# A change to a kernel

A Trainium2 kernel in raw Bass. Each change is traced through the code before it is run; then its result is given, and at the end why.

## The inputs

From the reference program:

~~~python
D_MODEL = 1024
BATCH = 1
SEQ = 256
DEPTH = 1
PLE_DIM = 256
MIX_WIDTH = D_MODEL
HG_WIDTH = D_MODEL // 2
HG_HEADS = 4
HG_DK = HG_WIDTH // HG_HEADS
HG_DV = HG_WIDTH // HG_HEADS
HG_CHUNK = 64
SB_WIDTH = MIX_WIDTH - HG_WIDTH
SB_HEADS = 8
SB_DH = SB_WIDTH // SB_HEADS
SB_BLOCK = 128
D_FF = -(-8 * D_MODEL // (3 * 256)) * 256
IN_COLS = 4 * HG_WIDTH + 3 * SB_WIDTH
EPS = 1e-6
D_MIX = D_MODEL
D_LRU = D_MIX // 2
LRU_HEADS = 8
LRU_HEAD_DIM = D_LRU // LRU_HEADS
CONV_WIDTH = 4
LRU_C = 8.0
D_GLA = D_MIX - D_LRU
GLA_HEADS = 4
GLA_DV = D_GLA // GLA_HEADS
GLA_DK = GLA_DV // 2
GLA_GATE_RANK = 16
GLA_GATE_NORM = 16.0
GLA_CHUNK = 64
N_GROUPS = 4
EXPERTS_PER_GROUP = 8
N_EXPERTS = N_GROUPS * EXPERTS_PER_GROUP
TOP_K = 2
D_EXPERT = D_MODEL // 2
MOE_BLOCK = 256
D_IN_PROJ = 2 * D_LRU + 2 * GLA_HEADS * GLA_DK + 2 * D_GLA + GLA_GATE_RANK
_drawn_inputs = setup_inputs
def setup_inputs(seed=0):
    out = dict(first_inputs(seed))
    for name, value in second_inputs(seed + 1).items():
        if name != "x":
            out[name + "_2"] = value
    return out
def setup_inputs(seed=0):
    import zlib
    import numpy as np
    out = dict(_drawn_inputs(seed))
    spreads = {}
    factors = {'conv_b_2': 3.393,
     'lru_br_2': 23.312,
     'lru_bi_2': 7.56,
     'gla_ba_2': 8.0,
     'b_coarse_2': 28.581,
     'b_fine_2': 8.0}
    for name, (base, spread) in spreads.items():
        noise = np.random.default_rng([zlib.crc32(name.encode()), seed]).standard_normal(out[name].shape)
        drawn = base * np.exp(spread * noise) if base else spread * noise
        out[name] = __import__('jax').numpy.asarray(drawn.astype(out[name].dtype))
    for name, factor in factors.items():
        out[name] = (out[name] * factor).astype(out[name].dtype)
    return out
~~~

## The kernel

This version passes the check below. Parts that the changes do not touch are left out, as marked.

~~~python
from contextlib import ExitStack
import concourse.bass as bass
from concourse import mybir
F32 = mybir.dt.float32
F32R = mybir.dt.float32r
I32 = mybir.dt.int32
U32 = mybir.dt.uint32
ALU = mybir.AluOpType
ACT = mybir.ActivationFunctionType
AX = mybir.AxisListType
P = 128
EPS = 1e-6
# ... lines 13 to 15 left out
def build_program(nc, d, out):
    T, D = d["x"].shape[1:]
    KT = D // P
    TT = T // P
    D_FF = d["w_down"].shape[1]
    IN1 = d["w_in"].shape[2]
# ... lines 22 to 24 left out
    HT = HW // P
# ... lines 26 to 28 left out
    SCALE_SB = float(SB_DH) ** -0.5
# ... lines 30 to 43 left out
    CH = 2048
    assert (T, D, DE, NE) == (256, 1024, 512, 32) and HW == 512
    ctx = ExitStack()
    with ctx:
# ... lines 48 to 59 stand in the diff
                       (("wout1", D // 512), ("pgate", D // 512), ("wout2", D // 512))):
            group, rounds = layers[0][0], 0
            for layer, n in layers:
                for j in range(2):
                    shared[f"{layer}_full{j}"] = (f"{group}_slot{j}_full", 16 * rounds)
                    shared[f"{layer}_hi{j}"] = (f"{group}_slot{j}_hi", 2 * rounds)
                    shared[f"{layer}_lo{j}"] = (f"{group}_slot{j}_lo", 2 * rounds)
# ... lines 67 to 73 stand in the diff
                "dve": ["hid_ready", "yt_out0", "yt_out1", "byt_out0", "byt_out1"],
                "pe": ["down_done", "gu_free0", "gu_free1", "d_free0", "d_free1"]}
        for names in FREE.values():
            for name in names:
# ... lines 78 to 84 stand in the diff
                ("act_b", (("lam", 3), ("glr_out", 1), ("gv_out", 2), ("ga", 5), ("ge_ready", 4),
                           ("lgate_out", 8), ("lru_a", 1), ("lru_th", 1), ("gelu_tanh", 1),
# ... lines 87 to 93 stand in the diff
                ("dve_b", (("gs_ready", 2), ("lam_v", 3), ("conv", 16), ("ls_ready", 1),
                           ("b64_ready", 8), ("b256_ready", 2), ("la_ready", 4), ("gi_ready", 1),
                           ("gelu_a", 2), ("gelu_in", 1), ("a2_ready", 1), ("lru_m", 1),
                           ("gelu_y", 1), ("u_ready", 1), ("lru_h", 4), ("og_rinv", 2),
                           ("og_normed", 2), ("x2_ready", 8), ("cs_ready", 1), ("a_set", 1),
                           ("dm_ready", 1), ("h2lo", 4), ("tbl_ready", 2), ("psel_ready", 2), ("pw_ready", 2),
# ... lines 100 to 106 stand in the diff
                          ("gl_done", 6), ("og_done", 2), ("og_ss", 2), ("lgt_done", 1), ("lg_done", 1),
                          ("tok_done", 4), ("rank_done", 1), ("xtok_done", 4), ("xs_done", 8), ("pwt_done", 2),
                          ("pw_done", 1), ("yt_done", 8), ("comb_done", 4)))):
            done = 0
            for name, n in steps:
                shared[name] = (f"{engine}_steps", done)
                done += n
        sems = {}
        def sem(name):
            name, _ = shared.get(name, (name, 0))
            if name not in sems:
                sems[name] = ctx.enter_context(nc.semaphore(name))
            return sems[name]
# ... lines 120 to 125 left out
        slot = [Wlo[:, i * CH:(i + 1) * CH] for i in range(6)]
# ... lines 127 to 129 left out
        projR = sb("projR", [P, (IN1 // P) * T])
        R24, R24_r = with_float32r("R24", [P, 3 * KT * T])
        hT = sb("hT", [P, KT * T])
        mixin = sb("mixin", [P, KT * T])
# ... lines 134 to 140 left out
        uT = R24[:, 0:KT * T]
# ... lines 142 to 147 left out
        ident = sb("ident", [P, P])
        ones = sb("ones", [P, T])
# ... lines 150 to 156 left out
        epsc = sb("epsc", [P, 1])
        vrow = sb("vrow", [P, P])
        brow = sb("brow", [P, P])
# ... lines 160 to 163 left out
        VROWS = [("attn_pre_norm", KT), ("hg_lower_gamma", 2 * HT), ("hg_out_norm", HT),
# ... lines 165 to 172 left out
        NV = at
        def v(name, k=0):
            return vec[:, VO[name] + k:VO[name] + k + 1]
        bank = [ctx.enter_context(nc.psum_tensor(f"bank{i}", [P, 512], F32)) for i in range(8)]
        def tile(region, k, n=1):
            return region[:, k * T:(k + n) * T]
# ... lines 179 to 188 left out
        crep = sb("crep", [P, KT * 36])
        csil = sb("csil", [P, KT])
        cnow = crep[:, KT * 32:KT * 36]
        def upto(name, value=1):
            _, before = shared.get(name, (name, 0))
            return sem(name), value + before
        def signal_free(e, engine):
# ... lines 196 to 202 stand in the diff
        wout2 = ("wout2", d["w_out_2"][0], D // 256, (2, 3), (6, 7, 8, 9), (2, 3), SRC_LO)
        IN2_FULL = IN2 // 256 * 256
        HALF = CH // 2
        def sp_load(sp, layer, i, j):
            name, w, _, sl = layer[:4]
            sp.dma_start(slot[sl[j]].rearrange("p (k n) -> p k n", k=KT),
                         w.rearrange("(k p) n -> p k n", p=P)[:, :, bass.ds(i * 512 + j * 256, 256)]
                         ).then_inc(sem(f"{name}_full{j}"), 16)
        def sp_dense(sp, layer):
            name, n = layer[0], layer[2]
            for j in range(2):
                sp_load(sp, layer, 0, j)
# ... lines 215 to 218 left out
        def act_hi(act, layer, i, j):
            name, sl, parts = layer[0], layer[3], layer[4]
            act.wait_ge(*upto(f"{name}_full{j}", i * 16 + 16))
            for h in range(2):
                c = slice(h * HALF, (h + 1) * HALF)
                act.activation(slot_r[parts[2 * j]][:, c], slot[sl[j]][:, c], ACT.Copy
                               ).then_inc(sem(f"{name}_hi{j}"), 1)
        def dve_lo(dve, layer, i, j):
            name, sl, parts = layer[0], layer[3], layer[4]
            for h in range(2):
                c = slice(h * HALF, (h + 1) * HALF)
                dve.wait_ge(*upto(f"{name}_hi{j}", i * 2 + (h + 1)))
                dve.tensor_tensor(slot_r[parts[2 * j + 1]][:, c], slot[sl[j]][:, c],
                                  slot_r[parts[2 * j]][:, c].bitcast(F32), ALU.subtract
                                  ).then_inc(sem(f"{name}_lo{j}"), 1)
        def act_first(act, layer):
            for j in range(2):
                act_hi(act, layer, 0, j)
        def dve_first(dve, layer):
            for j in range(2):
                dve_lo(dve, layer, 0, j)
        def act_dense(act, layer, dst, func=ACT.Copy):
            name, n, bk = layer[0], layer[2], layer[5]
            def copy_out(i, j):
                act.activation(dst[:, bass.ds(i * 1024 + j * 512, 512)], bank[bk[j]][:, :], func
                               ).then_inc(sem(f"{name}_out{j}"), 1)
            with act.Fori(1, n // 2) as i:
                for j in range(2):
                    act.wait_ge(*upto(f"{name}_done{j}", i))
                    act_hi(act, layer, i, j)
                    copy_out(i - 1, j)
            for j in range(2):
                act.wait_ge(*upto(f"{name}_done{j}", n // 2))
                copy_out(n // 2 - 1, j)
        def dve_dense(dve, layer):
            with dve.Fori(1, layer[2] // 2) as i:
                for j in range(2):
                    dve_lo(dve, layer, i, j)
        def act_source(act, name, src, at, ready):
            for b in range(4):
                ready(b)
                act.activation(tile(R24_r[:, at[0]:at[0] + KT * T], 2 * b, 2), tile(src, 2 * b, 2),
                               ACT.Copy).then_inc(sem(f"{name}_src_hi"), 1)
        def dve_source(dve, name, src, at):
            for b in range(4):
                dve.wait_ge(*upto(f"{name}_src_hi", b + 1))
                dve.tensor_tensor(tile(R24_r[:, at[1]:at[1] + KT * T], 2 * b, 2),
                                  tile(src, 2 * b, 2),
                                  tile(R24_r[:, at[0]:at[0] + KT * T], 2 * b, 2).bitcast(F32),
                                  ALU.subtract).then_inc(sem(f"{name}_src_lo"), 1)
        def pe_chunk(pe, b, parts, at, name):
            w_hi, w_lo = slot_r[parts[0]], slot_r[parts[1]]
            x_hi, x_lo = (R24_r[:, a:a + KT * T] for a in at)
            for t in range(2):
                for k in range(KT):
                    c = slice(k * 256 + t * P, k * 256 + (t + 1) * P)
                    o = b[:, t * T:(t + 1) * T]
                    pe.matmul(o, w_hi[:, c], tile(x_hi, k), start=(k == 0), stop=False)
                    pe.matmul(o, w_hi[:, c], tile(x_lo, k), start=False, stop=False)
                    mm = pe.matmul(o, w_lo[:, c], tile(x_hi, k), start=False, stop=(k == KT - 1))
            mm.then_inc(sem(name), 1)
# ... lines 280 to 287 left out
        def rms_of(name):
            return rms[:, T:2 * T] if name == "nsb" else rms[:, 0:T]
        def act_norm(act, name, src, n, width, ready, layer=None):
            for b in range(n // 2):
                ready(b)
                act.activation(tile(sq, 2 * b, 2), tile(src, 2 * b, 2), ACT.Square
                               ).then_inc(sem(f"{name}_sq"), 1)
            if layer:
                act_first(act, layer)
            act.activation(small[:, 63:64], epsc[:, :], ACT.Sqrt).then_inc(sem("root_table"), 1)
            act.wait_ge(*upto(f"{name}_ss"))
            act.activation(rms_of(name), bank[7][:, 0:T], ACT.Sqrt, bias=epsc[:, :],
                           scale=1.0 / width).then_inc(sem(f"{name}_rms"), 1)
        def pe_norm(pe, name, n):
            for k in range(n):
                if k % 2 == 0:
                    pe.wait_ge(*upto(f"{name}_sq", k // 2 + 1))
                mm = pe.matmul(bank[7][:, 0:T], ones[:, 0:P], tile(sq, k),
                               start=(k == 0), stop=(k == n - 1))
            mm.then_inc(sem(f"{name}_ss"), 1)
        def dve_norm(dve, name, src, gain, dst, n):
            dve.wait_ge(*upto(f"{name}_rms"))
            dve.reciprocal(rms_of(name), rms_of(name)).then_inc(sem(f"{name}_rinv"), 1)
            dve.wait_ge(*upto(f"{name}_rinv"))
            for k in range(n):
                dve.scalar_tensor_tensor(out=tile(dst, k), in0=tile(src, k), scalar=gain(k),
                                         in1=rms_of(name), op0=ALU.mult, op1=ALU.mult
                                         ).then_inc(sem(f"{name}_out"), 1)
# ... lines 316 to 361 left out
        ed = [uT[:, 0:1024], uT[:, 1024:2048]]
# ... lines 363 to 367 left out
        def mod_row(b):
            return mixin[:, b * 512:(b + 1) * 512]
        block = ctx.enter_context(nc.Block())
        ffn_g = d["w_gate_up"][0].rearrange("(k p) n -> p k n", p=P)
        ffn_d = d["w_down"][0].rearrange("(k p) n -> p k n", p=P)
# ... lines 373 to 407 stand in the diff
            def ffn_load(i, first):
                if not first:
                    sp.wait_ge(*upto("gate_lo", i))
                sp.dma_start(slot[0].rearrange("p (k n) -> p k n", k=KT),
                             ffn_g[:, :, bass.ds(i * 256, 256)]).then_inc(sem("gate_full"), 16)
                if not first:
                    sp.wait_ge(*upto("up_lo", i))
                sp.dma_start(slot[1].rearrange("p (k n) -> p k n", k=KT),
                             ffn_g[:, :, bass.ds(i * 256 + D_FF, 256)]).then_inc(sem("up_full"), 16)
                if not first:
                    sp.wait_ge(*upto("down_lo", i))
                sp.dma_start(slot[4].rearrange("p (k n) -> p k n", k=2),
                             ffn_d[:, bass.ds(i * 2, 2), :]).then_inc(sem("down_full"), 16)
            ffn_load(0, True)
            with sp.Fori(1, NF) as i:
                ffn_load(i, False)
            sp.dma_start(slot[5].rearrange("p (k n) -> p k n", k=PLE // P),
# ... lines 425 to 427 left out
            sp.wait_ge(*upto("wout1_lo1", 4))
# ... lines 429 to 436 stand in the diff
                for r in range(2):
# ... lines 438 to 491 left out
        def _(pool):
            pool.memset(ones[:, :], 1.0).then_inc(sem("ones_set"), 1)
            pool.memset(ident[:, :], 0.0).then_inc(sem("c0"), 1)
            pool.memset(tri_ge[:, :], 1.0).then_inc(sem("c0"), 1)
            pool.memset(tri_lt[:, :], 1.0).then_inc(sem("c0"), 1)
            pool.memset(epsc[:, :], EPS).then_inc(sem("c0"), 1)
            pool.memset(negm[:, :], -1.0).then_inc(sem("c0"), 1)
            pool.memset(bigm[:, :], 0.0).then_inc(sem("c0"), 1)
            pool.memset(lmask[:, :, :], 0.0).then_inc(sem("c0"), 1)
            pool.wait_ge(*upto("c0", 7))
# ... lines 502 to 536 left out
                               pattern=[[-GLA_CHUNK, P // GLA_CHUNK], [0, GLA_CHUNK]],
                               channel_multiplier=1).then_inc(sem("c1"), 1)
# ... lines 539 to 549 stand in the diff
                pool.memset(z, 0.0).then_inc(sem("lv_zero"), 1)
            pool.wait_ge(*upto("q_ready"))
            pool.memset(S4[:, :], 0.0).then_inc(sem("lv_zero"), 1)
# ... lines 553 to 559 stand in the diff
                      allow_small_or_imprecise_dtypes=True).then_inc(sem("iotas"), 1)
            pool.iota(iotc[:, :], pattern=[[0, TT], [1, NG]], base=0, channel_multiplier=0,
# ... lines 562 to 582 left out
            for name, part, tiles in (("h1_ready", "npost_out", 2), ("h2_ready", "nfpost_out", 2),
                                      ("h3_ready", "ple_ready", 1)):
                for b in range(4):
                    pool.wait_ge(*upto(part, tiles * (b + 1)))
# ... lines 587 to 627 left out
        def _(act):
            signal_free(act, "act")
            act.dma_start(x_tok.rearrange("p (t n) -> p t n", t=TT),
                          d["x"][0].rearrange("(t p) n -> p t n", p=P)).then_inc(sem("x_in"), 16)
            for name, n in VROWS[1::2]:
                act.dma_start(vrow[VO[name]:VO[name] + n, :], vector_rows(name)
                              ).then_inc(sem("v_in"), 16)
            act.dma_start(brow[0:6 * KT, :], d["b_ada_2"].rearrange("a (k p) -> (a k) p", p=P)
# ... lines 636 to 662 stand in the diff
            act.activation(S4[:, :], tile(projR, 0, 4), ACT.Sigmoid).then_inc(sem("hg_sig"), 1)
            act.wait_ge(*upto("f_ready", 4))
            act.activation(tile(projR, 4, 4), tile(projR, 4, 4), ACT.Sigmoid, scale=-1.0
                           ).then_inc(sem("hg_sig"), 1)
            act.activation(G4[:, :], tile(projR, 12, 4), ACT.Sigmoid).then_inc(sem("hg_sig"), 1)
            act.activation(T4[:, :], T4[:, :], ACT.Ln).then_inc(sem("g_ready"), 1)
            for n, dst in enumerate((V4, SV4)):
                for t in range(TT):
                    act.wait_ge(*upto("vtok_done", n * TT + t + 1))
                    act.activation(dst[:, t * HW:(t + 1) * HW], bank[2 + t][:, :], ACT.Copy
                                   ).then_inc(sem("vtok_ready"), 1)
            for h in range(SB_HEADS):
                act.wait_ge(*upto("z_done", h + 1))
                act.activation(zb[:, h * 384:(h + 1) * 384], bank[h % 4][:, 0:384], ACT.Copy,
                               scale=SCALE_SB).then_inc(sem("z_out"), 1)
            for li in range(len(ALL_LEVELS)):
# ... lines 679 to 682 left out
                    act.activation(lb_, zb, ACT.Abs).then_inc(sem("sp"), 1)
                elif li == 2:
                    act.wait_ge(*upto("sp", 1))
                    act.activation(lb_, lb_, ACT.Exp, scale=-1.0).then_inc(sem("sp"), 1)
# ... lines 687 to 697 stand in the diff
                act.activation(zb[:, h * 384:(h + 1) * 384], zb[:, h * 384:(h + 1) * 384], ACT.Exp
                               ).then_inc(sem("a_ready"), 1)
            for b in range(2):
                act.wait_ge(*upto("ohg_done", b + 1))
                act.activation(tile(mixin, 2 * b, 2), bank[b][:, :], ACT.Copy
                               ).then_inc(sem("ohg_out"), 1)
            act_norm(act, "nhg", mixin, HT, HW, lambda b: act.wait_ge(*upto("ohg_out", b + 1)))
            for b in range(2):
                act.wait_ge(*upto("osb_done", b + 1))
                act.activation(tile(mixin, HT + 2 * b, 2), bank[2 + b][:, :], ACT.Copy
# ... lines 708 to 722 left out
            act.activation(slot_r[6], slot[0], ACT.Copy).then_inc(sem("gate_hi"), 1)
            act.wait_ge(*upto("up_full", 16))
            act.activation(slot_r[8], slot[1], ACT.Copy).then_inc(sem("up_hi"), 1)
            act_norm(act, "nffn", hT, KT, D, lambda b: act.wait_ge(*upto("h1_ready", b + 1)))
            act.wait_ge(*upto("wout1_out1", 2))
            act_source(act, "ffn", uT, SRC_HI, lambda b: act.wait_ge(*upto("nffn_out", 2 * b + 2)))
            def ffn_parts(i, last):
# ... lines 730 to 732 left out
                if not last:
                    act.wait_ge(*upto("gate_full", i * 16 + 32))
                    act.activation(slot_r[6], slot[0], ACT.Copy).then_inc(sem("gate_hi"), 1)
                act.wait_ge(*upto("down_full", i * 16 + 16))
                act.wait_ge(*upto("down_done", i))
                act.activation(slot_r[10], slot[4], ACT.Copy).then_inc(sem("down_hi"), 1)
                act.wait_ge(*upto("hid_ready", i + 1))
                act.activation(T4_r[:, 0:512], S4[:, 512:1024], ACT.Copy).then_inc(sem("hid_hi"), 1)
                if not last:
                    act.wait_ge(*upto("up_full", i * 16 + 32))
                    act.wait_ge(*upto("up_done", i + 1))
                    act.activation(slot_r[8], slot[1], ACT.Copy).then_inc(sem("up_hi"), 1)
# ... lines 745 to 751 left out
            act_norm(act, "nfpost", mixT, KT, D, lambda b: act.wait_ge(*upto("y_out", b + 1)),
# ... lines 753 to 757 left out
            act_source(act, "pgate", hT, SRC_LO, lambda b: act.wait_ge(*upto("h2_ready", b + 1)))
            act.wait_ge(*upto("vec_ready", 2))
# ... lines 760 to 762 left out
            act.activation(lru[:, 0:HT], lru[:, 0:HT], ACT.Exp, scale=-1.0).then_inc(sem("lam"), 1)
            act.wait_ge(*upto("lam", 2))
            act.activation(lru[:, 0:HT], lru[:, 0:HT], ACT.Ln, bias=1.0).then_inc(sem("lam"), 1)
            act_dense(act, pgate, mixT, ACT.Sigmoid)
            def shift(name, mod_tile):
                for k in range(KT):
                    act.wait_ge(*upto(f"{name}_out", k + 1))
                    act.activation(tile(uT, k), tile(uT, k), ACT.Identity,
                                   bias=modT[:, mod_tile + k:mod_tile + k + 1]
                                   ).then_inc(sem(f"{name}_shift"), 1)
            act_first(act, proj2)
            act_norm(act, "nmix2", hT, KT, D, lambda b: act.wait_ge(*upto("h3_ready", b + 1)))
# ... lines 775 to 779 left out
            act.activation(glr[:, :], bank[4][0:GATE_RANK, 0:T], ACT.Copy).then_inc(sem("glr_out"), 1)
# ... lines 781 to 787 left out
            for k in range(GLA_QT):
                act.activation(lsx[:, k * T:(k + 1) * T], bank[4][:, k * T:(k + 1) * T], ACT.Identity,
                               bias=v("gla_ba_2", k)).then_inc(sem("ga"), 1)
# ... lines 791 to 800 left out
            act.activation(e2[0], b64, ACT.Exp, scale=IG).then_inc(sem("ge_ready"), 1)
            act.activation(e2[1], b64, ACT.Exp, scale=-IG).then_inc(sem("ge_ready"), 1)
            for n in range(2):
                act.wait_ge(*upto("gd_ready", 2 * n + 2))
                act.activation(e2[n], e2[n], ACT.Exp, scale=IG).then_inc(sem("ge_ready"), 1)
            for n, (b0, dst, bias) in enumerate(((0, T4, "lru_br_2"), (2, G4, "lru_bi_2"))):
                act.wait_ge(*upto("lgate_done", n + 1))
                for k in range(HT):
                    act.activation(tile(dst, k), bank[b0 + k // 2][:, (k % 2) * T:(k % 2 + 1) * T],
                                   ACT.Sigmoid, bias=v(bias, k)).then_inc(sem("lgate_out"), 1)
            act.wait_ge(*upto("la_ready", HT))
            act.activation(A8, T4[:, :], ACT.Exp).then_inc(sem("lru_a"), 1)
            act.activation(th, T4[:, :], ACT.Tanh, scale=-1.0).then_inc(sem("lru_th"), 1)
            act.wait_ge(*upto("gelu_in"))
            act.activation(gel, gel, ACT.Tanh, scale=SQRT_2_OVER_PI).then_inc(sem("gelu_tanh"), 1)
            act.wait_ge(*upto("lru_m"))
            act.activation(th, th, ACT.Sqrt).then_inc(sem("lru_root"), 1)
            act.activation(tile(projR, 16, 4), tile(projR, 16, 4), ACT.Silu
                           ).then_inc(sem("gout_ready"), 1)
            for b in range(2):
# ... lines 821 to 823 left out
                act.activation(tile(XC, 2 * b, 2), bank[b][:, :], ACT.Copy).then_inc(sem("og_out"), 1)
# ... lines 825 to 829 left out
            for b in range(2):
                act.wait_ge(*upto("og_ss", b + 1))
                act.activation(rms[:, b * 512:(b + 1) * 512], bank[2 + b][:, :], ACT.Sqrt,
                               bias=epsc[:, :], scale=1.0 / P).then_inc(sem("og_rms"), 1)
# ... lines 834 to 836 left out
            act_norm(act, "nffn2", hT, KT, D, lambda b: act.wait_ge(*upto("x2_ready", 2 * b + 2)))
            shift("nffn2", 3 * KT)
            act.wait_ge(*upto("lgt_done"))
            act.activation(lgT, bank[0][0:NL, 0:T], ACT.Copy).then_inc(sem("lgt_out"), 1)
# ... lines 841 to 861 left out
            def window(par, name, count):
# ... lines 863 to 870 left out
                act.activation(yb, bank[4 + par][:, 0:256], ACT.Copy).then_inc(sem(f"{name}y_out{par}"), 1)
# ... lines 872 to 896 left out
            for n in range(8):
                act.wait_ge(*upto("yt_done", n + 1))
                act.activation(ystok[:, n * 512:(n + 1) * 512], bank[n][:, :], ACT.Copy
                               ).then_inc(sem("yt_out"), 1)
            for t in range(TT):
                act.wait_ge(*upto("x3_ready", t * 2 + 2))
                act.activation(R24[:, t * D:(t + 1) * D], x2tok[:, t * D:(t + 1) * D], ACT.Square,
                               accum_out=rs[:, 20 + t:21 + t]).then_inc(sem("fin_ss"), 1)
                act.wait_ge(*upto("fin_ss", t + 1))
                act.activation(rs[:, 22 + t:23 + t], rs[:, 20 + t:21 + t], ACT.Sqrt, bias=epsc[:, :],
                               scale=1.0 / D).then_inc(sem("fin_rms"), 1)
        @block.tensor
# ... lines 909 to 959 stand in the diff
                for t in range(TT):
                    if n:
                        pe.wait_ge(*upto("vtok_ready", t + 1))
                    for c in range(4):
                        mm = pe.transpose(bank[2 + t][:, c * P:(c + 1) * P],
                                          half(projR, first + c, t), ident[:, :])
                    mm.then_inc(sem("vtok_done"), 1)
            pe.wait_ge(*upto("vtok_ready", 2 * TT))
            for h in range(SB_HEADS):
# ... lines 969 to 971 left out
                q, k = tile(projR, 16 + h // 2)[r, :], tile(projR, 20 + h // 2)[r, :]
# ... lines 973 to 978 stand in the diff
                if li >= 2:
                    pe.wait_ge(*upto("lv_out", 2 * (li - 1)))
                for h in range(HG_HEADS):
                    b = bank[2 * (li % 2) + h // 2]
                    for t in range(TT):
# ... lines 984 to 986 left out
                        mm = pe.matmul(b[:, (h % 2) * T + t * P:(h % 2) * T + (t + 1) * P],
                                       kd[li % 2][:, h * T + kt * P:h * T + (kt + 1) * P],
# ... lines 989 to 994 stand in the diff
            for h in range(HG_HEADS):
                for t in range(TT):
# ... lines 997 to 1002 stand in the diff
                    mm = pe.transpose(bank[4 + b][:, c * P:(c + 1) * P],
                                      mod_row(b)[:, c * P:(c + 1) * P], ident[:, :])
                mm.then_inc(sem("mod_done"), 1)
            pe.wait_ge(*upto("const", 6))
            pe.wait_ge(*upto("mod_ready", ADA_B))
# ... lines 1008 to 1053 left out
            def down(i, first, last):
                pe.wait_ge(*upto("down_lo", i + 1))
                pe.wait_ge(*upto("hid_lo", i + 1))
                for k in range(2):
                    x_hi, x_lo = T4_r[:, k * T:(k + 1) * T], T4_r[:, 512 + k * T:512 + (k + 1) * T]
                    for m in range(KT):
                        o = bank[2 + m // 2][:, (m % 2) * T:(m % 2 + 1) * T]
                        c = slice(k * D + m * P, k * D + (m + 1) * P)
                        pe.matmul(o, slot_r[10][:, c], x_hi,
                                  start=(first and k == 0 and m % 2 == 0), stop=False,
                                  skip_group_check=True)
                        pe.matmul(o, slot_r[10][:, c], x_lo, start=False, stop=False,
                                  skip_group_check=True)
# ... lines 1067 to 1084 left out
            pe.wait_ge(*upto("pT_ready"))
# ... lines 1086 to 1293 left out
            for c in range(SLOTS // P):
                for b in range(2):
                    for k in range(4):
                        mm = pe.transpose(bank[2 * c + b][:, k * P:(k + 1) * P],
                                          ysT[:, 4 * b + k, c * P:(c + 1) * P], ident[:, :])
                    mm.then_inc(sem("yt_done"), 1)
            pe.wait_ge(*upto("yt_out", 8))
            for t in range(TT):
                for b in range(2):
                    for c in range(SLOTS // P):
                        mm = pe.matmul(bank[2 * t + b][:, :], PwT[:, c, t * P:(t + 1) * P],
                                       ystok[:, c * D + b * 512:c * D + (b + 1) * 512],
                                       start=(c == 0), stop=(c == SLOTS // P - 1))
                    mm.then_inc(sem("comb_done"), 1)
        @block.vector
# ... lines 1309 to 1318 stand in the diff
            dve.wait_ge(*upto("csil_ready"))
            dve.wait_ge(*upto("ones_set"))
# ... lines 1321 to 1329 stand in the diff
                dve.tensor_scalar(tile(T4, h), tile(T4, h), small[:, 8 + h:9 + h],
                                  small[:, 4 + h:5 + h], ALU.mult, ALU.add
                                  ).then_inc(sem("f_ready"), 1)
            dve.wait_ge(*upto("hg_sig", 2))
            dve.wait_ge(*upto("proj1_out0", IN1 // 512))
            dve.tensor_tensor(tile(projR, 0, 4), tile(projR, 0, 4), S4[:, :], ALU.mult
                              ).then_inc(sem("q_ready"), 1)
            dve.wait_ge(*upto("hg_sig", 4))
            for h in range(HT):
                dve.tensor_scalar(tile(projR, 4 + h), tile(projR, 4 + h), small[:, 8 + h:9 + h], None,
# ... lines 1340 to 1456 left out
            dve.wait_ge(*upto("mod_ready", ADA_B))
# ... lines 1458 to 1489 left out
            dve.scalar_tensor_tensor(out=ls, in0=ls, scalar=0.0, in1=lsx[:, 512:1024], op0=ALU.min,
                                     op1=ALU.subtract).then_inc(sem("ls_ready"), 1)
# ... lines 1492 to 1583 left out
            for b in range(2):
                dve.wait_ge(*upto("og_rms", b + 1))
                c = slice(b * 512, (b + 1) * 512)
                dve.reciprocal(rms[:, c], rms[:, c]).then_inc(sem("og_rinv"), 1)
# ... lines 1588 to 1652 left out
            dve.tensor_tensor(val(4), val(6), val(5), ALU.subtract).then_inc(sem("dm_ready"), 1)
            for b in range(4):
                dve.wait_ge(*upto("h2tok", b + 1))
                c = slice(b * 512, (b + 1) * 512)
                dve.tensor_tensor(h2_lo[:, c], bank[4 + b][:, :], h2_hi[:, c].bitcast(F32),
                                  ALU.subtract).then_inc(sem("h2lo"), 1)
# ... lines 1659 to 1708 left out
            with dve.Fori(0, NE // 2) as i:
                for par in range(2):
# ... lines 1711 to 1714 left out
                    with dve.If(count > 0):
                        hidden(par, "", i + 1)
                        last = i + 1 if par else i
                        dve.wait_ge(*upto(f"yt_out{1 - par}", last))
                        dve.wait_ge(*upto(f"byt_out{1 - par}", last * (NWIN - 1)))
# ... lines 1720 to 1747 left out
            for t in range(TT):
                dve.wait_ge(*upto("fin_rms", t + 1))
                dve.wait_ge(*upto("gfin_in", 16))
                dve.reciprocal(rs[:, 22 + t:23 + t], rs[:, 22 + t:23 + t]).then_inc(sem("fin_rinv"), 1)
# ... lines 1752 to 1778 left out
~~~

## The check

Each version is built for the chip and then run in the instruction-level simulator with its race detector on. The run must end, and the outputs must be finite and agree with the reference within bounds. A version can fail by a data race, a semaphore race, a deadlock, NaN or inf, wrong values, a read of memory that it has not written, or a refusal by the build. The simulator fills memory that was never written with NaN and refuses most reads of bytes that still belong to an earlier tile. The race detector takes semaphore waits and drains, with what follows from them, as order. Queue order serves between TensorE's matmuls and transposes, except in the row-tile case below; on another engine it does not order a compute instruction's write after an earlier compute instruction's read, whatever the distance. It also counts as data races, when nothing orders them, two engines on one PSUM bank and 32-partition quadrant, reads included; two matmuls from different row tiles of one tiling mode into one bank and quadrant; and two Pool instructions in which different Q7 cores both read or both write the same 16 partitions, the cores being counted from each operand's start partition. A wait on an engine's compute instruction covers its earlier compute instructions. Most reads of SBUF or PSUM bytes last written under another tensor's name are refused, padding included.

## Change 1, to the kernel above

~~~diff
--- before.py
+++ after.py
@@ -48,12 +48,13 @@
         def sb(name, shape, dt=F32):
             return ctx.enter_context(nc.sbuf_tensor(name, shape, dt))
         shared, outs = {}, 0
-        for n, (norm, tiles) in enumerate((("n1", KT), ("nhg", HT), ("nsb", HT), ("npost", KT),
+        for n, (norm, tiles) in enumerate((("n1", 0), ("nhg", HT), ("nsb", HT), ("npost", KT),
                                            ("nffn", KT), ("nfpost", KT), ("nmix2", KT),
                                            ("nffn2", KT))):
             for part in ("ss", "rms", "rinv"):
                 shared[f"{norm}_{part}"] = (f"norm_{part}", n)
-            shared[f"{norm}_sq"] = ("norm_sq", outs // 2)
+            if tiles:
+                shared[f"{norm}_sq"] = ("norm_sq", outs // 2)
             shared[f"{norm}_out"] = ("norm_out", outs)
             outs += tiles
         for layers in ((("proj1", IN1 // 512), ("proj2", IN2 // 512)),
@@ -67,7 +68,7 @@
                     shared[f"{layer}_done{j}"] = (f"{group}_slot{j}_done", rounds)
                     shared[f"{layer}_out{j}"] = (f"{group}_bank{j}_out", rounds + 1)
                 rounds += n
-        for n, layer in enumerate(("proj1", "wout1", "ffn", "pgate", "proj2", "wout2")):
+        for n, layer in enumerate(("wout1", "ffn", "pgate", "proj2", "wout2")):
             for part in ("hi", "lo"):
                 shared[f"{layer}_src_{part}"] = (f"src_{part}", 4 * n)
         FREE = {"act": ["proj1_out0", "proj1_out1", "wout1_out0", "wout1_out1", "silu_ready"],
@@ -78,7 +79,7 @@
                 shared.setdefault(name, (name, 1))
         levels = 8
         for engine, steps in (
-                ("act_a", (("hT_ready", 4), ("vec_ready", 2), ("pT_ready", 1), ("lb_ready", 2),
+                ("act_a", (("vec_ready", 2), ("x_hi", 8), ("hT_ready", 4), ("pT_ready", 1), ("lb_ready", 2),
                            ("csig_ready", 1), ("hg_sig", 4), ("g_ready", 1), ("vtok_ready", 4),
                            ("z_out", 8), ("e_ready", levels), ("a_ready", 8),
                            ("ohg_out", 2), ("osb_out", 2), ("y_out", 4), ("pp_out", 4))),
@@ -87,7 +88,7 @@
                            ("lru_root", 1), ("gout_ready", 1), ("og_out", 2), ("og_sq", 2),
                            ("og_rms", 2), ("lgt_out", 1), ("ec_ready", 1), ("h2tok", 4),
                            ("e21_ready", 1), ("x2tok", 4), ("xs_out", 8), ("pwt_out", 2), ("yt_out", 8))),
-                ("dve_a", (("lbd_ready", 1), ("csil_ready", 1), ("crep_ready", 8), ("f_ready", 4),
+                ("dve_a", (("x_lo", 8), ("lbd_ready", 1), ("csil_ready", 1), ("crep_ready", 8), ("f_ready", 4),
                            ("q_ready", 1), ("k_ready", 4), ("hgate_ready", 1), ("b_ready", 4),
                            ("mod_ready", 3),
                            ("sx_ready", 8), ("ohg_ready", 1), ("ple_ready", 4))),
@@ -100,7 +101,7 @@
                            ("x3_ready", 4))),
                 ("pool_a", (("lv_zero", 5), ("z_pos", 8), ("sp_full", 8), ("lm_ready", 8),
                             ("h1_ready", 4), ("h2_ready", 4), ("h3_ready", 4))),
-                ("pe_a", (("xT_done", 4), ("vT_done", 1), ("vtok_done", 4), ("z_done", 8),
+                ("pe_a", (("vT_done", 1), ("xT_done", 4), ("pT_done", 1), ("vtok_done", 4), ("z_done", 8),
                           ("lv_done", levels + 1), ("mod_done", 3), ("sx_done", 8),
                           ("ohg_done", 2), ("osb_done", 2), ("y_done", 1), ("pp_done", 4))),
                 ("pe_b", (("glr_done", 1), ("gv_done", 2), ("ga_done", 1), ("lgate_done", 2),
@@ -196,7 +197,7 @@
             for name in FREE[engine]:
                 e.drain().then_inc(sem(name), 1)
         SRC_LO, SRC_HI = (0, KT * T), (KT * T, 2 * KT * T)
-        proj1 = ("proj1", d["w_in"][0], IN1 // 256, (0, 1), (6, 7, 8, 9), (0, 1), SRC_HI)
+        proj1 = ("proj1", d["w_in"][0], IN1 // 256, (0, 1), (6, 7, 8, 9), (0, 1), SRC_LO)
         wout1 = ("wout1", d["w_out"][0], D // 256, (2, 3), (0, 1, 4, 5), (2, 3), SRC_LO)
         pgate = ("pgate", d["ple_gate"][0], D // 256, (2, 3), (6, 7, 8, 9), (2, 3), SRC_LO)
         proj2 = ("proj2", d["w_in_2"][0], IN2 // 256, (0, 1), (6, 7, 8, 9), (0, 1), SRC_HI)
@@ -373,35 +374,40 @@
         NF = D_FF // 256
         ada_w = d["w_ada_2"][0].rearrange("(k p) n -> p k n", p=P)
         ADA_B = 6 * D // CH
-        ADA_SLOTS = ((4, 5, 10), (2, 3, 11))
-        ADA_AFTER = ((0,), (1, 2))
-        assert IN1 // 512 == KT - 1
+        ADA_GROUPS = [(b, k) for b in range(ADA_B) for k in range(KT)]
+        ADA_RING = (2, 3, 4, 5, 11, 0, 1)
+        ADA_EARLY = 5
+        XT_BANKS = (2, 3, 5, 6)
+        ADA_ROW_LEVELS = (3, 5, 8)
+        def ada_slot(g):
+            return ADA_RING[g % len(ADA_RING)]
+        def ada_round(g):
+            return g // len(ADA_RING) + 1
         @block.sync
         def _(sp):
             for name, n in VROWS[0::2]:
                 sp.dma_start(vrow[VO[name]:VO[name] + n, :], vector_rows(name)
                              ).then_inc(sem("v_in"), 16)
-            sp.wait_ge(*upto("x_in", 16))
-            def ada_load(k, par, b):
-                sp.dma_start(slot[ADA_SLOTS[par][b]],
-                             ada_w[:, bass.ds(k, 1), b * CH:(b + 1) * CH].rearrange(
-                                 "p k n -> p (k n)")).then_inc(sem(f"ada_full{b}{par}"), 16)
+            def ada_load(g):
+                b, k = ADA_GROUPS[g]
+                if g >= len(ADA_RING):
+                    sp.wait_ge(*upto("ada_done", g - len(ADA_RING) + 1))
+                sp.dma_start(slot[ada_slot(g)],
+                             ada_w[:, k, b * CH:(b + 1) * CH]
+                             ).then_inc(sem(f"ada_full{ada_slot(g)}"), 16)
             for j in range(2):
                 sp_load(sp, proj1, 0, j)
-            for k in range(2):
-                for b in range(ADA_B):
-                    ada_load(k, k, b)
-            with sp.Fori(0, (KT - 2) // 2) as i:
-                for par in range(2):
-                    r = i * 2 + (1 + par)
-                    for j in range(2):
-                        sp.wait_ge(*upto(f"proj1_lo{j}", r * 2))
-                        sp_load(sp, proj1, r, j)
-                        for b in ADA_AFTER[j]:
-                            sp.wait_ge(*upto(f"ada_done{b}", r))
-                            ada_load(r + 1, par, b)
-            for b in range(2):
-                sp.wait_ge(*upto(f"ada_done{b}", KT))
+            for i in range(1, IN1 // 512):
+                for j in range(2):
+                    sp.wait_ge(*upto(f"proj1_lo{j}", i * 2))
+                    sp_load(sp, proj1, i, j)
+                if i >= 2:
+                    ada_load(i - 2)
+            for j in range(2):
+                sp.wait_ge(*upto(f"proj1_lo{j}", IN1 // 512 * 2))
+            for g in range(ADA_EARLY, len(ADA_GROUPS)):
+                ada_load(g)
+            sp.wait_ge(*upto("ada_done", len(ADA_GROUPS)))
             sp_dense(sp, wout1)
             sp.wait_ge(*upto("wout1_done0", 2))
             sp.wait_ge(*upto("wout1_done1", 2))
@@ -429,8 +435,6 @@
             sp_dense(sp, pgate)
             sp.wait_ge(*upto("gate_lo", NF))
             sp.wait_ge(*upto("up_lo", NF))
-            for b in range(ADA_B):
-                sp.wait_ge(*upto(f"ada_done{b}", KT))
             sp.wait_ge(*upto("bd_zero", 2))
             for dst, w in ((wrb, "lru_wr_2"), (wib, "lru_wi_2")):
                 wv = d[w][0].rearrange("(n two) i j -> two i n j", two=2)
@@ -539,11 +543,6 @@
             pool.affine_select(out=lmask[:, DIAG, :], in_=lmask[:, DIAG, :],
                                compare_op=ALU.not_equal, fill=1.0, base=0, pattern=[[-1, P]],
                                channel_multiplier=1).then_inc(sem("c1"), 1)
-            pool.wait_ge(*upto("crep_ready", KT))
-            with pool.Fori(0, KT - 1) as i:
-                pool.wait_ge(*upto("ada_done2", i + 1))
-                pool.tensor_copy(cnow, crep[:, bass.ds(i * 32 + 32, 32)]
-                                 ).then_inc(sem("cnow_ready"), 1)
             pool.wait_ge(*upto("proj1_done0", IN1 // 512))
             pool.wait_ge(*upto("proj1_done1", IN1 // 512))
             for z in (kd[0], qd[0], kd[1], qd[1]):
@@ -553,7 +552,7 @@
             pool.wait_ge(*upto("vtok_done", 2 * TT))
             pool.memset(wrb[:, :], 0.0).then_inc(sem("bd_zero"), 1)
             pool.memset(wib[:, :], 0.0).then_inc(sem("bd_zero"), 1)
-            pool.wait_ge(*upto("vT_done"))
+            pool.wait_ge(*upto("pT_done"))
             pool.iota(iot[:, :], pattern=[[1, SLOTS]], base=0, channel_multiplier=0,
                       allow_small_or_imprecise_dtypes=True).then_inc(sem("iotas"), 1)
             pool.iota(iotg[:, :], pattern=[[0, TT], [1, NE]], base=0, channel_multiplier=0,
@@ -636,27 +635,39 @@
                           ).then_inc(sem("v_in"), 16)
             act.dma_start(p_tok[:, :].rearrange("p (t n) -> p t n", t=TT),
                           d["p"][0, 0].rearrange("(t p) n -> p t n", p=P)).then_inc(sem("v_in"), 16)
-            for b in range(4):
-                act.wait_ge(*upto("xT_done", b + 1))
-                act.activation(tile(hT, 2 * b, 2), bank[b][:, :], ACT.Copy
-                               ).then_inc(sem("hT_ready"), 1)
-            act.wait_ge(*upto("c0", 7))
-            act_norm(act, "n1", hT, KT, D, lambda b: act.wait_ge(*upto("hT_ready", b + 1)))
             act.wait_ge(*upto("vT_done"))
             act.activation(vec[:, 0:NV], bank[4][:, 0:NV], ACT.Copy).then_inc(sem("vec_ready"), 1)
             act.activation(badaT[:, :], bank[4][:, P:P + 6 * KT], ACT.Copy
                            ).then_inc(sem("vec_ready"), 1)
+            act.wait_ge(*upto("vec_ready", 2))
+            for k in range(KT):
+                act.wait_ge(*upto("xT_done", k // 2 + 1))
+                act.activation(tile(R24_r, k), bank[XT_BANKS[k // 2]][:, (k % 2) * T:(k % 2 + 1) * T],
+                               ACT.Copy, scale=v("attn_pre_norm", k)).then_inc(sem("x_hi"), 1)
+            act_first(act, proj1)
+            act.wait_ge(*upto("c0", 7))
+            for b in range(4):
+                act.wait_ge(*upto("x_lo", 2 * b + 2))
+                act.activation(tile(mixin, 2 * b, 2), bank[XT_BANKS[b]][:, :], ACT.Square
+                               ).then_inc(sem("n1_sq"), 1)
+            for b in range(4):
+                act.activation(tile(hT, 2 * b, 2), bank[XT_BANKS[b]][:, :], ACT.Copy
+                               ).then_inc(sem("hT_ready"), 1)
+            act.wait_ge(*upto("n1_ss"))
+            act.activation(rms_of("n1"), bank[7][:, 0:T], ACT.Sqrt, bias=epsc[:, :],
+                           scale=1.0 / D).then_inc(sem("n1_rms"), 1)
+            act.wait_ge(*upto("pT_done"))
             act.activation(pT[:, :], bank[5][:, :], ACT.Copy).then_inc(sem("pT_ready"), 1)
             act.wait_ge(*upto("lbd_ready"))
             act.activation(small[:, 4:8], small[:, 0:4], ACT.Sigmoid).then_inc(sem("lb_ready"), 1)
             act.activation(small[:, 8:12], small[:, 0:4], ACT.Sigmoid, scale=-1.0
                            ).then_inc(sem("lb_ready"), 1)
-            act.wait_ge(*upto("vec_ready", 2))
             act.activation(small[:, 16:24], vec[:, VO["c_2"]:VO["c_2"] + KT], ACT.Sigmoid
                            ).then_inc(sem("csig_ready"), 1)
-            act_first(act, proj1)
-            act_source(act, "proj1", uT, SRC_HI, lambda b: act.wait_ge(*upto("n1_out", 2 * b + 2)))
-            act_dense(act, proj1, projR)
+            with act.Fori(1, IN1 // 512) as i:
+                for j in range(2):
+                    act.wait_ge(*upto(f"proj1_done{j}", i))
+                    act_hi(act, proj1, i, j)
             act.wait_ge(*upto("proj1_out0", IN1 // 512))
             act.wait_ge(*upto("proj1_out1", IN1 // 512))
             act.activation(T4[:, :], tile(projR, 4, 4), ACT.Sigmoid).then_inc(sem("hg_sig"), 1)
@@ -687,11 +698,12 @@
                 elif li == 3:
                     act.wait_ge(*upto("sp", 2))
                     act.activation(lb_, lb_, ACT.Ln, bias=1.0).then_inc(sem("sp"), 1)
-                elif li - 4 in range(ADA_B):
-                    act.wait_ge(*upto(f"ada_done{li - 4}", KT))
-                    act.activation(mod_row(li - 4), bank[li][:, :], ACT.Copy
+                if li in ADA_ROW_LEVELS:
+                    b = ADA_ROW_LEVELS.index(li)
+                    act.wait_ge(*upto("ada_done", (b + 1) * KT))
+                    act.activation(mod_row(b), bank[4 + b][:, :], ACT.Copy
                                    ).then_inc(sem("ada_row"), 1)
-            act.wait_ge(*upto("ada_done1", KT))
+            act.wait_ge(*upto("ada_done", len(ADA_GROUPS)))
             act_first(act, wout1)
             for h in range(SB_HEADS):
                 act.wait_ge(*upto("sx_ready", h + 1))
@@ -909,51 +921,53 @@
         def _(pe):
             signal_free(pe, "pe")
             pe.wait_ge(*upto("ident_set"))
+            pe.wait_ge(*upto("v_in", 16 * (len(VROWS) + 2)))
+            pe.transpose(bank[4][:, 0:NV], vrow[0:NV, :], ident[0:NV, 0:NV])
+            pe.transpose(bank[4][:, P:P + 6 * KT], brow[0:6 * KT, :], ident[0:6 * KT, 0:6 * KT]
+                         ).then_inc(sem("vT_done"), 1)
             pe.wait_ge(*upto("x_in", 16))
             for b in range(4):
                 for k in range(2):
                     for t in range(TT):
-                        mm = pe.transpose(bank[b][:, k * T + t * P:k * T + (t + 1) * P],
+                        mm = pe.transpose(bank[XT_BANKS[b]][:, k * T + t * P:k * T + (t + 1) * P],
                                           x_tok[:, t * D + (2 * b + k) * P:t * D + (2 * b + k + 1) * P],
                                           ident[:, :])
                 mm.then_inc(sem("xT_done"), 1)
+            def ada(g):
+                b, k = ADA_GROUPS[g]
+                pe.wait_ge(*upto(f"ada_full{ada_slot(g)}", 16 * ada_round(g)))
+                for j in range(4):
+                    mm = pe.matmul(bank[4 + b][32 * j:32 * j + 32, :], crep[:, k * 32:(k + 1) * 32],
+                                   slot[ada_slot(g)][:, j * 512:(j + 1) * 512],
+                                   start=(k == 0), stop=(k == KT - 1), skip_group_check=True)
+                mm.then_inc(sem("ada_done"), 1)
+            def proj1_chunk(r, j):
+                pe.wait_ge(*upto(f"proj1_lo{j}", r * 2 + 2))
+                pe.wait_ge(*upto(f"proj1_out{j}", r))
+                pe_chunk(pe, bank[j], proj1[4][2 * j:2 * j + 2], SRC_LO, f"proj1_done{j}")
+            pe.wait_ge(*upto("x_lo", KT))
             pe.wait_ge(*upto("ones_set"))
-            pe_norm(pe, "n1", KT)
-            pe.wait_ge(*upto("v_in", 16 * (len(VROWS) + 2)))
-            pe.transpose(bank[4][:, 0:NV], vrow[0:NV, :], ident[0:NV, 0:NV])
-            pe.transpose(bank[4][:, P:P + 6 * KT], brow[0:6 * KT, :], ident[0:6 * KT, 0:6 * KT])
+            proj1_chunk(0, 0)
+            for k in range(KT):
+                if k % 2 == 0:
+                    pe.wait_ge(*upto("n1_sq", k // 2 + 1))
+                mm = pe.matmul(bank[7][:, 0:T], ones[:, 0:P], tile(mixin, k),
+                               start=(k == 0), stop=(k == KT - 1))
+            mm.then_inc(sem("n1_ss"), 1)
+            proj1_chunk(0, 1)
+            pe.wait_ge(*upto("hT_ready", 4))
             for k in range(PLE // P):
                 for t in range(TT):
                     mm = pe.transpose(bank[5][:, k * T + t * P:k * T + (t + 1) * P],
                                       p_tok[:, t * PLE + k * P:t * PLE + (k + 1) * P], ident[:, :])
-            mm.then_inc(sem("vT_done"), 1)
-            def ada(n, par, b, c, first, last):
-                pe.wait_ge(*upto(f"ada_full{b}{par}", n * 16 + 16))
-                for j in range(4):
-                    mm = pe.matmul(bank[4 + b][32 * j:32 * j + 32, :],
-                                   c, slot[ADA_SLOTS[par][b]][:, j * 512:(j + 1) * 512],
-                                   start=first, stop=last, skip_group_check=True)
-                mm.then_inc(sem(f"ada_done{b}"), 1)
+            mm.then_inc(sem("pT_done"), 1)
+            with pe.Fori(1, IN1 // 512) as r:
+                for j in range(2):
+                    proj1_chunk(r, j)
             pe.wait_ge(*upto("crep_ready", KT))
             pe.wait_ge(*upto("pT_ready"))
-            for b in range(ADA_B):
-                ada(0, 0, b, crep[:, 0:32], True, False)
-            pe.wait_ge(*upto("proj1_src_lo", 4))
-            def proj1_round(r, n, par, last):
-                for j in range(2):
-                    pe.wait_ge(*upto(f"proj1_lo{j}", r * 2 + 2))
-                    pe.wait_ge(*upto(f"proj1_out{j}", r))
-                    pe_chunk(pe, bank[j], proj1[4][2 * j:2 * j + 2], SRC_HI, f"proj1_done{j}")
-                    for b in ADA_AFTER[j]:
-                        if b == 0:
-                            pe.wait_ge(*upto("cnow_ready", r + 1))
-                        ada(n, par, b, cnow, False, last)
-            proj1_round(0, 0, 1, False)
-            with pe.Fori(1, KT // 2 - 1) as n:
-                for par in range(2):
-                    proj1_round(n * 2 + (par - 1), n, par, False)
-            for par in range(2):
-                proj1_round(KT - 3 + par, KT // 2 - 1, par, par == 1)
+            for g in range(3):
+                ada(g)
             pe.wait_ge(*upto("proj1_out0", IN1 // 512))
             pe.wait_ge(*upto("proj1_out1", IN1 // 512))
             for n, first in enumerate((8, 24)):
@@ -973,6 +987,8 @@
                 pe.matmul(bank[h % 4][:, 0:256], k[:, 0:P], q[:, 0:T], start=True, stop=True)
                 pe.matmul(bank[h % 4][:, 256:384], k[:, P:T], q[:, P:T], start=True, stop=True
                           ).then_inc(sem("z_done"), 1)
+            for g in range(3, 6):
+                ada(g)
             pe.wait_ge(*upto("z_out", SB_HEADS))
             for li, L in enumerate(ALL_LEVELS):
                 pe.wait_ge(*upto("qk_ready", 2 * li + 2))
@@ -989,6 +1005,8 @@
                                        qd[li % 2][:, h * T + qt * P:h * T + (qt + 1) * P],
                                        start=True, stop=True)
                 mm.then_inc(sem("lv_done"), 1)
+                for g in range(6 + 2 * li, 8 + 2 * li):
+                    ada(g)
             pe.wait_ge(*upto("k_ready", 4))
             pe.wait_ge(*upto("q_ready"))
             pe.wait_ge(*upto("lv_out", 2 * (len(ALL_LEVELS) - 1)))
@@ -997,6 +1015,8 @@
                     mm = pe.matmul(bank[h // 2][:, (h % 2) * T + t * P:(h % 2) * T + (t + 1) * P],
                                    half(projR, 4 + h, t), half(projR, h, t), start=True, stop=True)
             mm.then_inc(sem("lv_done"), 1)
+            for g in range(22, 24):
+                ada(g)
             for b in range(ADA_B):
                 pe.wait_ge(*upto("ada_row", b + 1))
                 for c in range(4):
@@ -1309,10 +1329,19 @@
         def _(dve):
             signal_free(dve, "dve")
             dve.wait_ge(*upto("vec_ready", 2))
+            for k in range(KT):
+                dve.wait_ge(*upto("x_hi", k // 2 * 2 + 2))
+                dve.scalar_tensor_tensor(
+                    out=tile(R24_r[:, KT * T:2 * KT * T], k),
+                    in0=bank[XT_BANKS[k // 2]][:, (k % 2) * T:(k % 2 + 1) * T],
+                    scalar=v("attn_pre_norm", k), in1=tile(R24_r, k).bitcast(F32),
+                    op0=ALU.mult, op1=ALU.subtract).then_inc(sem("x_lo"), 1)
+            dve_first(dve, proj1)
             g = VO["hg_lower_gamma"]
             dve.tensor_tensor(small[:, 0:4], vec[:, g:g + HT], vec[:, g + HT:g + 2 * HT],
                               ALU.subtract).then_inc(sem("lbd_ready"), 1)
-            dve_norm(dve, "n1", hT, lambda k: v("attn_pre_norm", k), uT, KT)
+            dve.wait_ge(*upto("n1_rms"))
+            dve.reciprocal(rms_of("n1"), rms_of("n1")).then_inc(sem("n1_rinv"), 1)
             dve.wait_ge(*upto("csig_ready"))
             dve.tensor_tensor(csil[:, :], small[:, 16:24], vec[:, VO["c_2"]:VO["c_2"] + KT], ALU.mult
                               ).then_inc(sem("csil_ready"), 1)
@@ -1321,9 +1350,20 @@
             for k in range(KT):
                 dve.tensor_scalar(crep[:, k * 32:(k + 1) * 32], ones[:, 0:32], csil[:, k:k + 1], None,
                                   ALU.mult).then_inc(sem("crep_ready"), 1)
-            dve_first(dve, proj1)
-            dve_source(dve, "proj1", uT, SRC_HI)
-            dve_dense(dve, proj1)
+            rinv1 = rms_of("n1").unsqueeze(1).to_broadcast([P, 2, T])
+            def proj1_out(i, j):
+                dve.wait_ge(*upto(f"proj1_done{j}", i + 1))
+                dve.tensor_tensor(
+                    projR[:, bass.ds(i * 1024 + j * 512, 512)].rearrange("p (t n) -> p t n", t=2),
+                    bank[j][:, :].rearrange("p (t n) -> p t n", t=2), rinv1, ALU.mult
+                ).then_inc(sem(f"proj1_out{j}"), 1)
+            dve.wait_ge(*upto("n1_rinv"))
+            with dve.Fori(1, IN1 // 512) as i:
+                for j in range(2):
+                    dve_lo(dve, proj1, i, j)
+                    proj1_out(i - 1, j)
+            for j in range(2):
+                proj1_out(IN1 // 512 - 1, j)
             dve.wait_ge(*upto("lb_ready", 2))
             dve.wait_ge(*upto("hg_sig", 1))
             for h in range(HT):
~~~

### Trace

1. Hunks in order.
- `n1` tile count becomes 0 and its `_sq` leaves `norm_sq`.
- `proj1` leaves the `src_hi`/`src_lo` list.
- `act_a` gains `x_hi` and puts `vec_ready` first; `dve_a` gains `x_lo`; `pe_a` is reordered and gains `pT_done`.
- `proj1` reads SRC_LO.
- Ada weights move to 24 groups over slots 2, 3, 4, 5, 11, 0, 1, with one `ada_done`.
- SP issues proj1 loads statically; a late `ada_done` wait goes.
- Pool loses the `cnow` copies; its iotas wait on `pT_done`.
- ACT writes the hi part from banks 2, 3, 5, 6, squares into `mixin`, and copies ada rows at levels 3, 5, 8.
- PE reorders transposes and spreads ada over z, levels and the final scores.
- DVE forms the lo part and evacuates proj1 scaled by `rinv1`.

2. Norm counters. `n1` adds no outs, so `nhg_out` and `nhg_sq` start at 0, and `n1_sq` is its own semaphore rising to 4. `norm_ss`, `norm_rms` and `norm_rinv` keep n=0 for n1, and each is still incremented once. These agree.

3. Step counters. ACT order is vec 2, x_hi 8, hT 4, pT 1, lb 2, csig 1, as listed. DVE order is x_lo 8, lbd 1, csil 1, crep 8, as listed. PE order is vT 1, xT 4, pT 1, vtok 4, z 8, then `lv_done`, `mod_done`. `lv_done` is reserved `levels + 1` = 9. The PE loop increments it once per entry of ALL_LEVELS and once after, so that length matters (step 9).

4. Can DVE and ACT meet in a transposed bank? ACT reads bank 2 for k=0,1, and DVE waits `x_hi` 2 before reading it. For k=7 it waits 8. ACT's Square on bank XT_BANKS[b] waits `x_lo` 2b+2, after both DVE reads of that bank; the hT copies follow in ACT's program after `x_lo` 8. PE's p transposes into bank 5 wait `hT_ready` 4. Ada starts after `pT_ready`, which covers bank 5 and, being a later ACT instruction, banks 4 and 6. No pair is left open here.

5. Operands. The new `scalar_tensor_tensor` has one PSUM tensor and one SBUF tensor, within the one-PSUM-input limit that the Trainium skill's PSUM page sets for VectorE. ACT takes a [P,1] scale, which its engine accepts. `rinv1` is [P,2,T] with a zero step, matching the bank view. Arithmetic: W·(g·x)·rinv per token equals the former product, since rinv varies only along tokens.

6. proj1 pipeline. Trip 0: `dve_first` raises lo0 and lo1 to 2. PE waits lo 2 and the out semaphore at 0+1, met by ACT's drain. DVE's first out needs `proj1_done0` 1, which follows that wait, so the two incrementers cannot be confused. Trip i=1: ACT waits done 1 and rewrites slot_r[6]; DVE waits hi 3 and 4 before writing slot_r[7]; PE round 1 waits lo 4 and out 2. Trip i=3: done 3, hi 7 and 8, lo 8, out 4. Last, i=6: done 6, hi 13 and 14, lo 14; DVE then evacuates round 6 after done 7. Is there a cycle at n1? PE does chunk (0,0), the ones matmuls, chunk (0,1), then waits hT; ACT needs only `x_lo` for squares and hT, and `n1_ss` afterwards. It progresses.

7. Ada ring. SP loads g=0..4 into slots 2, 3, 4, 5, 11 at i=2..6. After lo 14, g=5 goes to slot 0 and g=6 to slot 1, both drained by the hi and lo passes. g=7 waits `ada_done` 1 and reuses slot 2, round 2, full at 32. g=23 uses index 2, slot 4, round 4, full at 64, after `ada_done` 17. Each slot has its own semaphore and at most one load in flight. Whether scratch such as `kd` or `zb` shares slots 0 to 5 during the levels is in left-out lines. wout1 touches slots 2, 3, 0, 1, 4, 5 only after `ada_done` 24.

8. PE's ada trips: g=0..2 after proj1, 3..5 after z, then `range(6 + 2 * li, 8 + 2 * li)`. li=0 gives 6, 7 (count 8); li=4 gives 14, 15 (count 16); li=7 gives 20, 21 (count 22). After the final scores come 22 and 23, giving 24. Each bank starts at k=0 and stops at k=7. The four matmuls write different column tiles on distinct quadrants, so no accumulation bits are lost.

9. Who copies the rows? ACT has `ADA_ROW_LEVELS = (3, 5, 8)` and, inside `for li in range(len(ALL_LEVELS)):`, `if li in ADA_ROW_LEVELS`. What is that length? ALL_LEVELS is defined out of view, but three lines fix it: `lv_done` is reserved levels+1 with `levels = 8`; the final scores reuse banks 0 and 1 after `lv_out` 2*(len-1), which is right only if the last level used banks 2 and 3, an odd li; and the groups 6+2li run up to 21 before 22 and 23, which needs li=7 as last. A length of 9 would raise `ada_done` past 24 and shift `mod_done`. So li runs 0..7.

10. ACT by hand. li=3: waits `ada_done` 8, copies bank 4, `ada_row` 1. li=5: waits 16, reached after PE's li=4, copies bank 5, `ada_row` 2. li=6 and 7 copy nothing. li=8 does not occur, so `mod_row(2)` is never written and `ada_row` stays 2. The removed branch had copied at li 4, 5 and 6, giving 3.

11. PE's tail is `for b in range(ADA_B): pe.wait_ge(*upto("ada_row", b + 1))` with ADA_B = 6144/2048 = 3. b=0 and b=1 pass; b=2 waits for 3. No printed line after the loop increments `ada_row`; ACT goes on to `ada_done` 24, wout1 and `sx_ready`. PE never reaches `mod_done` 3, DVE's `mod_ready` stops short, and everything behind PE stalls. Could a left-out line supply the third increment? The passing version reached exactly 3 from its own branch, so it needed no extra increment; none is visible.

12. Weighing. The scaled evacuation, the bank handovers and the ring hold on printed lines; slot sharing and the homes of `x_tok` and `sq` are unseen. The missing row copy is met on every schedule. The forecast is that PE hangs waiting for the third `ada_row`.

Verdict before the run: it deadlocks (chance of passing: 7 in 100).

### Result

The version deadlocked.

~~~text
DeadlockException: Deadlock detected!
simulate(): machine quiescent with 38 timeline(s) still parked — deadlock:
  core 0 I-143: parked on SemWait { wait: SyncWait { sync_type: semaphore, id: 115, ant_name: Some("wout1_slot0_lo"), wait_mode: sem_ge_imm, wait_value: Some(2), wait_reg: None }, receive_overhead_ns: 0 }
  core 0 I-2018: parked on SemWait { wait: SyncWait { sync_type: semaphore, id: 181, ant_name: Some("ada_row"), wait_mode: sem_ge_imm, wait_value: Some(3), wait_reg: None }, receive_overhead_ns: 29 }
  core 0 I-4275: parked on SemWait { wait: SyncWait { sync_type: semaphore, id: 131, ant_name: Some("pe_a_steps"), wait_mode: sem_ge_imm, wait_value: Some(30), wait_reg: None }, receive_overhead_ns: 7 }
  core 0 I-486: parked on SemWait { wait: SyncWait { sync_type: semaphore, id: 135, ant_name: Some("norm_out"), wait_mode: sem_ge_imm, wait_value: Some(10), wait_reg: None }, receive_overhead_ns: 35 }
[cut]
~~~

## Trying a fix

Steps 10 and 11 found this fault: `I-2018` is parked on `ada_row` at 3, and `I-4275` on `pe_a_steps` at 30, the third `mod_done`. The 8 in `ADA_ROW_LEVELS` must become 7, the last trip, just before ACT's own wait for all 24 groups.

~~~diff
--- before.py
+++ after.py
@@ -379,5 +379,5 @@
         ADA_EARLY = 5
         XT_BANKS = (2, 3, 5, 6)
-        ADA_ROW_LEVELS = (3, 5, 8)
+        ADA_ROW_LEVELS = (3, 5, 7)
         def ada_slot(g):
             return ADA_RING[g % len(ADA_RING)]
~~~

At li 7 ACT waits `ada_done` 24 and copies bank 6, so `ada_row` reaches 3. PE gets to groups 22 and 23 with `lv_out` 14, which likely needs nothing from ACT after this copy, and the old code waited for the full count directly after the loop. The risk is a second fault that the deadlock hid: slot sharing between the ring and level scratch, or a race around `mixin` or bank 6. Chance of passing: 85 in 100.

The patched version passed the check.

The pass confirms that 7 is a trip the loop makes and that the third row copy was all the check lacked. The patch cures the fault: the row is written and signalled, and every moved group stays where it was. It gives up no overlap, as the same wait follows the loop. "Must become 7" is too strong: the third copy could also stand after that wait. The patched version was not run on a chip.

## Why change 1 failed

A copy tied to a trip number happens only if the loop makes that trip, and a wait for at least a count needs increments that add up to that count. The removed branch, `elif li - 4 in range(ADA_B)`, kept this by construction: it took its row index from `ADA_B`, the bound of PE's loop, and its trips all lay inside the levels.

The printed code and the message together settle the chip question: no instruction that can be reached supplies the third increment, so a chip would hang too, an unsatisfiable semaphore wait in the Trainium skill's terms (not run).

The trace in hindsight. Steps 9 to 11 decided it, and they hold. Step 9 rests on inference, as ALL_LEVELS is left out; the deadlock and the pass of the patched version bear it out. The deadlock also answers step 11's question: no left-out line that the run can reach supplies a third increment. Steps 7 and 12 left the slot sharing and the homes of `x_tok` and `sq` open; the patched version, which differs from the failing one only in the tuple, shows that the check objects to none of them.

To carry over. When work is attached to chosen trips of a loop through a tuple of indices, check every entry against the loop's last index, and count the increments made against the highest value waited for.
